# A change to a kernel

A Trainium2 kernel in raw Bass. Each change is traced through the code before it is run; then its result is given, and at the end why.

## The inputs

From the reference program:

~~~python
D_MODEL = 1024
BATCH = 1
SEQ = 512
DEPTH = 1
N_META = 16
EPS = 1e-6
NEG = -1e30
M_HEADS = 8
M_DQK = 64
M_DV = 128
M_CHUNK = 64
A_HEADS = 8
A_NOPE = 128
A_ROPE = 64
A_DV = 128
Q_LORA = 256
KV_LORA = 128
ROPE_THETA = 10000.0
Q_BLOCK = 128
N_EXPERTS = 32
TOP_K = 4
D_FF = 1024
SWIGLU_ALPHA = 1.702
SWIGLU_LIMIT = 7.0
MOE_BLOCK = 128
IN_SIZES = (M_HEADS * M_DQK, M_HEADS * M_DQK, M_HEADS * M_DV, M_HEADS * M_DV,
            2 * M_HEADS, 2 * M_HEADS, Q_LORA, KV_LORA, A_ROPE, 2 * D_MODEL)
D_IN = sum(IN_SIZES)
IN_OFFSETS = tuple(int(s) for s in np.cumsum(IN_SIZES)[:-1])
kernel_name = 'hybrid_mlstm_mla_moe_encoder'
_drawn_inputs = setup_inputs
def setup_inputs(seed: int = 0) -> dict:
    key = jax.random.key(seed)
    ks = jax.random.split(key, 22)
    f32 = jnp.float32
    def nrm(k, shape, scale):
        return jax.random.normal(k, shape, f32) * scale
    def gain(k, shape):
        return 1.0 + 0.02 * jax.random.normal(k, shape, f32)
    f_bias = jnp.linspace(3.0, 6.0, M_HEADS, dtype=f32)[None, None, :]
    return {
        'x': nrm(ks[0], (BATCH, SEQ, D_MODEL), 1.0),
        'meta_tokens': nrm(ks[1], (N_META, D_MODEL), 1.0),
        'norm_mix': gain(ks[2], (DEPTH, D_MODEL)),
        'w_in': nrm(ks[3], (DEPTH, D_MODEL, D_IN), D_MODEL ** -0.5),
        'm_b_i': nrm(ks[4], (DEPTH, 2, M_HEADS), 0.1),
        'm_b_f': f_bias + nrm(ks[5], (DEPTH, 2, M_HEADS), 0.1),
        'm_norm': gain(ks[6], (DEPTH, M_HEADS, M_DV)),
        'w_m_proj': nrm(ks[7], (DEPTH, M_HEADS * M_DV, D_MODEL), (M_HEADS * M_DV) ** -0.5),
        'a_w_uq': nrm(ks[8], (DEPTH, Q_LORA, A_HEADS, A_NOPE + A_ROPE), Q_LORA ** -0.5),
        'a_w_ukv': nrm(ks[9], (DEPTH, KV_LORA, A_HEADS, A_NOPE + A_DV), KV_LORA ** -0.5),
        'a_norm_q': gain(ks[10], (DEPTH, Q_LORA)),
        'a_norm_kv': gain(ks[11], (DEPTH, KV_LORA)),
        'w_a_proj': nrm(ks[12], (DEPTH, A_HEADS * A_DV, D_MODEL), (A_HEADS * A_DV) ** -0.5),
        'w_out': nrm(ks[13], (DEPTH, D_MODEL, D_MODEL), D_MODEL ** -0.5),
        'norm_ffn': gain(ks[14], (DEPTH, D_MODEL)),
        'w_router': nrm(ks[15], (DEPTH, D_MODEL, N_EXPERTS), D_MODEL ** -0.5),
        'b_router': nrm(ks[16], (DEPTH, N_EXPERTS), 0.01),
        'w1': nrm(ks[17], (DEPTH, N_EXPERTS, D_MODEL, 2 * D_FF), D_MODEL ** -0.5),
        'b1': nrm(ks[18], (DEPTH, N_EXPERTS, 2 * D_FF), 0.01),
        'w2': nrm(ks[19], (DEPTH, N_EXPERTS, D_FF, D_MODEL), D_FF ** -0.5),
        'b2': nrm(ks[20], (DEPTH, N_EXPERTS, D_MODEL), 0.01),
        'norm_final': gain(ks[21], (D_MODEL,)),
    }
def setup_inputs(seed=0):
    import zlib
    import numpy as np
    out = dict(_drawn_inputs(seed))
    spreads = {}
    factors = {'m_b_i': 22.425,
     'a_norm_q': 5.521,
     'a_norm_kv': 4.253,
     'b1': 21.918,
     'b2': 25.136,
     'norm_final': 7.527,
     'm_norm': 6.429,
     'norm_ffn': 2.782,
     'b_router': 3.472}
    for name, (base, spread) in spreads.items():
        noise = np.random.default_rng([zlib.crc32(name.encode()), seed]).standard_normal(out[name].shape)
        drawn = base * np.exp(spread * noise) if base else spread * noise
        out[name] = __import__('jax').numpy.asarray(drawn.astype(out[name].dtype))
    for name, factor in factors.items():
        out[name] = (out[name] * factor).astype(out[name].dtype)
    return out
~~~

## The kernel

This version passes the check below. Parts that the changes do not touch are left out, as marked.

~~~python
import numpy as np
from contextlib import ExitStack
import concourse.bass as bass
from concourse import mybir
F32 = mybir.dt.float32
BF16 = mybir.dt.bfloat16
I32 = mybir.dt.int32
ALU = mybir.AluOpType
ACT = mybir.ActivationFunctionType
AX = mybir.AxisListType
P = 128
D = 1024
KT = D // P
T = 512
META = 16
MT = T // P
TK = T + META
H = 8
PAIRS = H // 2
DQK, DV = 64, 128
NOPE, ROPE, ADV = 128, 64, 128
QL, KVL = 256, 128
E = 32
TOPK = 4
FF = 1024
BANK = 512
SLOT = 2048
SLOTS = 12
NEG = -1e30
EPS = 1e-6
C_Q, C_K, C_V, C_O = 0, 512, 1024, 2048
C_IF, C_CQ, C_CKV, C_KR, C_G = 3072, 3104, 3360, 3488, 3552
C_MISC = C_G - C_IF
CAP = 96
TT = CAP // 32
QR = D // 4
NQ = 18
MAXOVER = T * TOPK // (CAP + 1)
OVW = 24
SPARE = CAP
ROUND = 12582912.0
AT_H, AT_END = MT + 1, 2 * MT + 1
ACT_ML, DVE_ML, DVE_AT, DVE_MX = 24, 41, 21, 2
K_ID, K_ONE, K_MF, K_MB, K_US, K_IO, K_EPS, K_HALF, K_QTR, K_END = 0, 128, 256, 384, 512, 640, 672, 673, 674, 676
def constant_tables():
# ... lines 46 to 61 left out
    rope = np.stack([np.tile(cos, (4, 1)), np.concatenate([-sin, sin, -sin, sin])], 1)
# ... lines 63 to 69 left out
    def __init__(self, eng, sem, start=0, per=None):
        self.eng, self.sem, self.start, self.per, self.n = eng, sem, start, per, 0
    def did(self, ins):
        ins.then_inc(self.sem, 1)
        self.n += 1
    def settle(self):
        self.eng.wait_ge(self.sem, self.start + self.n)
    def alone(self, ins):
        self.did(ins)
        self.settle()
    def end(self):
        assert self.per is None or self.per == self.n, (self.per, self.n)
        return self.n
def program(nc, x, meta, norm_mix, w_in, m_b_i, m_b_f, m_norm, w_m_proj, w_uq, w_ukv, a_norm_q,
            a_norm_kv, w_a_proj, w_out, norm_ffn, w_router, b_router, w1, b1, w2, b2, norm_final,
            c_table, c_rope, c_pair, c_spare, out):
    with ExitStack() as ctx:
        build(ctx, nc, x, meta, norm_mix, w_in, m_b_i, m_b_f, m_norm, w_m_proj, w_uq, w_ukv,
              a_norm_q, a_norm_kv, w_a_proj, w_out, norm_ffn, w_router, b_router, w1, b1, w2, b2,
              norm_final, c_table, c_rope, c_pair, c_spare, out)
def build(ctx, nc, x, meta, norm_mix, w_in, m_b_i, m_b_f, m_norm, w_m_proj, w_uq, w_ukv, a_norm_q,
          a_norm_kv, w_a_proj, w_out, norm_ffn, w_router, b_router, w1, b1, w2, b2, norm_final,
          c_table, c_rope, c_pair, c_spare, out):
    def sb(name, cols, dt=F32, rows=P):
        return ctx.enter_context(nc.sbuf_tensor(name, [rows, cols], dt))
    def sem(name):
        return ctx.enter_context(nc.semaphore(name))
    def dram(name, shape, dt):
        return nc.dram_tensor(name, shape, dt, kind="Internal").ap()
    def view(t, at, *dims):
        n = 1
        for d in dims:
            n *= d
        v = t[:, at:at + n]
        if len(dims) == 2:
            v = v.rearrange("p (a b) -> p a b", a=dims[0])
        elif len(dims) == 3:
            v = v.rearrange("p (a b c) -> p a b c", a=dims[0], b=dims[1])
        return v
    ct = sb("ct", K_END)
    ident, ones = ct[:, K_ID:K_ID + P], ct[:, K_ONE:K_ONE + P]
    mask_f, mask_b = ct[:, K_MF:K_MF + P], ct[:, K_MB:K_MB + P]
    before = ct[:, K_US:K_US + P]
# ... lines 113 to 118 left out
    uT = view(uT_sb, 0, KT, TK)
    hm_sb = sb("hm_sb", H * T)
    hmT = view(hm_sb, 0, H, T)
# ... lines 122 to 131 left out
    def col(*dims):
        n = 1
        for d in dims:
            n *= d
        at_small[0] += n
        assert at_small[0] <= 1800, at_small
        return view(small, at_small[0] - n, *dims)
    g_mix = col(KT)
    g_q, g_kv = col(2), col(1)
    g_m = col(H)
# ... lines 142 to 147 left out
    g_pair = col(2)
# ... lines 149 to 152 left out
    PS = ctx.enter_context(nc.psum_tensor("PS", [P, 8, BANK], F32))
    m_dram = dram("m_dram", [64, T], F32)
    dve_steps, act_steps, pool_steps = sem("dve_steps"), sem("act_steps"), sem("pool_steps")
# ... lines 156 to 168 left out
    pe_q, pe_k, pe_v, pe_s, pe_o, pe_pv, pe_t = map(sem, ("pe_q", "pe_k", "pe_v", "pe_s", "pe_o", "pe_pv", "pe_t"))
    diag_ready, decay_ready, q_ready, k_ready, v_ready, s_used, oexp_ready, o_used = map(
        sem, ("diag_ready", "decay_ready", "q_ready", "k_ready", "v_ready", "s_used", "oexp_ready", "o_used"))
    pv_used, hss_ready, hrs_ready, h_ready, t_used = map(sem, ("pv_used", "hss_ready", "hrs_ready", "h_ready", "t_used"))
# ... lines 173 to 213 left out
    def slot(n):
        return n * SLOT
# ... lines 216 to 229 left out
    wv_s, wo_s = view(ring, slot(1), KT, 2 * DV), view(ring, slot(2), KT, 2 * DV)
    DEC = 9 * T
    def dec_f(hh, j):
        return view(ring, slot(3) + hh * DEC + j * T, T)
    def dec_b(hh, j):
        return view(ring, slot(3) + hh * DEC + (5 + j) * T, T)
    def diagonal(hh, d):
        at = slot(3) + hh * DEC + d * 5 * T
        return view(ring, at, MT, T + P)[:, :, 0:P]
    m_bc = view(ring, slot(8), 2, 2, T)
    v_sb = view(ring, slot(9), MT + 1, 2, DV + 1)
    qT, kT = view(ring, slot(10), T), view(ring, slot(10) + T, TK)
    o_sb = view(ring, slot(11), 2, T)
    h_sb = view(ring, slot(11) + 2 * T, 2, MT, DV)
# ... lines 244 to 286 left out
    CHUNK_SLOT = [0, 1, 2, 3, 8, 9, 10, 11, 4, 5, 6, 7]
# ... lines 288 to 291 left out
    def bank(b):
        return PS[:, b, :]
    def group(pe, out, pairs):
        for n, (w, r) in enumerate(pairs):
            last = nc.tensor.matmul(out, w, r, start=n == 0, stop=n == len(pairs) - 1)
        return last
    def passed(eng):
        eng.sem_inc(waits_passed, 1)
    def overflow(eng):
        eng.wait_ge(table_ready, 1)
        return eng.value_load(over_i[0:1, 2 * OVW:2 * OVW + 1], min_val=0, max_val=MAXOVER)
    block = ctx.enter_context(nc.Block())
    @block.sync
    def _(sp):
# ... lines 306 to 312 left out
        def load_ml(i, again):
            if again:
                sp.wait_ge(pe_k, i)
            sp.dma_start(wq_s, win[:, :, bass.ds(i * P + C_Q, P)]).then_inc(ml_w[0], 16)
            sp.dma_start(wk_s, win[:, :, bass.ds(i * P + C_K, P)]).then_inc(ml_w[0], 16)
            if again:
                sp.wait_ge(pe_v, i)
            sp.dma_start(wv_s, win[:, :, bass.ds(i * (2 * DV) + C_V, 2 * DV)]).then_inc(ml_w[1], 16)
            if again:
                sp.wait_ge(pe_o, i * 2)
            sp.dma_start(wo_s, win[:, :, bass.ds(i * (2 * DV) + C_O, 2 * DV)]).then_inc(ml_w[2], 16)
        load_ml(0, False)
        with sp.Fori(1, PAIRS) as i:
            load_ml(i, True)
        sp.wait_ge(pe_k, PAIRS)
        def load_at(i, again):
            if again:
                sp.wait_ge(pe_av2, i)
            for k in range(2):
                for c, w0, w in ((0, 0, NOPE), (2 * NOPE, NOPE, ROPE)):
                    sp.dma_start(w_q[:, k, c:c + 2 * w].rearrange("p (h n) -> p h n", h=2),
                                 wuq[:, k, bass.ds(i * 2, 2), w0:w0 + w]).then_inc(at_w, 16)
            sp.dma_start(w_kv, wukv[:, bass.ds(i * (2 * (NOPE + ADV)), 2 * (NOPE + ADV))]).then_inc(at_w, 16)
        load_at(0, False)
        with sp.Fori(1, PAIRS) as i:
            load_at(i, True)
        sp.wait_ge(t_used, H + 1)
        sp.dma_start(w_g[0], win[:, :, C_G:C_G + P]).then_inc(gx_w[0], 16)
        sp.dma_start(w_g[1], wmp[:, :, 0:P]).then_inc(gx_w[1], 16)
# ... lines 342 to 348 left out
        def load_w1(k, e):
            sp.dma_start(w1_c[k].rearrange("p c n -> p (c n)"),
                         w1v[:, bass.ds(e, 1), k, :].rearrange("p e n -> p (e n)")).then_inc(chunk_in[k], 16)
        def load_w2(c, e):
            sp.dma_start(w2_c[c], w2v[:, bass.ds(e, 1), 2 * c:2 * c + 2, :].rearrange("p e k n -> p (e k) n")).then_inc(chunk_in[8 + c], 16)
        def load_b1(n, e):
            for j in range(4):
                sp.dma_start(b1_bc[n][32 * j:32 * j + 32], b1_cols[bass.ds(e, 1), :, j, :].rearrange("e c n -> (e c) n").partition_broadcast(32)).then_inc(b1_in[n], 16)
        def load_up(i, n, e):
            for k in range(KT):
                if k < KT - 1:
                    sp.wait_ge(w1_used, i * (KT - 1) + (k + 2 - KT))
                else:
                    sp.wait_ge(pe_hid, i)
                load_w1(k, e)
                if k == 0:
                    load_b1(n, e)
        def load_down(i, e):
            for c in range(4):
                if c < 3:
                    sp.wait_ge(w2_used, i * 3 + (c - 2))
                else:
                    sp.wait_ge(pe_y, i)
                load_w2(c, e)
# ... lines 373 to 385 left out
        with sp.If(over > 0):
            with sp.Fori(0, over) as n:
# ... lines 388 to 390 left out
                for j in range(4):
                    sp.dma_start(tab_ov[32 * j:32 * j + 32], tab_by[:, bass.ds(first, TT), bass.ds(expert, 1), :].rearrange("p q e v -> p q (e v)")).then_inc(tabo_in, 16)
                load_up(n + E, 0, expert)
                load_down(n + E, expert)
# ... lines 395 to 403 left out
    def _(pool):
        st = Steps(pool, pool_steps)
        with nc.allow_non_contiguous_dma(reason="small vectors turned to columns"):
            pool.dma_start(g_mix, norm_mix.rearrange("(k p) -> p k", p=P)).then_inc(small_in, 16)
            pool.dma_start(g_q, a_norm_q.rearrange("(k p) -> p k", p=P)).then_inc(small_in, 16)
            pool.dma_start(g_kv, a_norm_kv.rearrange("(k p) -> p k", p=P)).then_inc(small_in, 16)
            pool.dma_start(g_m, m_norm.rearrange("h p -> p h")).then_inc(small_in, 16)
            st.alone(nc.gpsimd.memset(gate_bias, 0.0))
            for d in range(2):
# ... lines 413 to 436 left out
        pool.wait_ge(m_stored, 16)
        nc.gpsimd.memset(v_sb[:, :, :, DV:DV + 1], 1.0).then_inc(ones_ready, 1)
        with pool.Fori(0, PAIRS) as i:
            st = Steps(pool, pool_steps, i * 2 + base, 2)
# ... lines 441 to 444 left out
            for hh in range(2):
# ... lines 446 to 448 left out
                nc.gpsimd.tensor_tensor(hrs[:, hh, :], hrs[:, hh, :], half_bc, ALU.pow).then_inc(hrs_ready, 1)
            pool.wait_ge(decay_ready, i * 2 + 2)
            st.end()
        base += 2 * PAIRS
# ... lines 453 to 463 left out
        st = Steps(pool, pool_steps, base_p)
# ... lines 465 to 491 left out
        def gather(n, idx):
            for t in range(TT):
                pool.indirect_dma_start(out=xg[n][:, t, :], out_offset=None, in_=xt_dram,
                                        in_offset=bass.IndirectOffsetOnAxis(ap=idx[:, t:t + 1], axis=0)).then_inc(xg_in[n], 16)
        def add_rows(n, idx):
            for t in range(TT):
                pool.indirect_dma_start(out=acc_dram, out_offset=bass.IndirectOffsetOnAxis(ap=idx[:, t:t + 1], axis=0),
                                        in_=y_sb[n][:, t, :], in_offset=None, compute_op=ALU.add).then_inc(y_out[n], 16)
        def gather_expert(n, e, at, again=True):
            if again:
                pool.wait_ge(pe_tx, e * 2 - 2)
                passed(pool)
            nc.gpsimd.tensor_copy(idx_g[n].unsqueeze(2), idx4[:, :, bass.ds(e, 1)]).then_inc(idx_ready, 1)
            pool.wait_ge(idx_ready, at)
            passed(pool)
            gather(n, idx_g[n])
        def add_expert(n, e, at, again=True):
            pool.wait_ge(y_ready, e + 2)
            if again:
                pool.wait_ge(y_out[1 - n], (e + n) * 24)
            passed(pool)
            nc.gpsimd.tensor_copy(idx_s[n].unsqueeze(2), idx4[:, :, bass.ds(e, 1)]).then_inc(idx_ready, 1)
            pool.wait_ge(idx_ready, at)
            passed(pool)
            add_rows(n, idx_s[n])
# ... lines 517 to 544 left out
    def _(act):
        st = Steps(act, act_steps)
        for m in range(MT + 1):
            r = P if m < MT else META
            src = xs[:, m, :] if m < MT else meta_sb[0:META, :]
            act.wait_ge(x_tile_in[m], 16)
            act.wait_ge(sumsq_x, m)
            nc.scalar.activation(junk[0:r, 0:D], src, ACT.Square, accum_out=ss[0:r, m:m + 1]).then_inc(sumsq_x, 1)
        act.wait_ge(sumsq_x, MT + 1)
        act.wait_ge(minus_abs, 1)
        st.alone(nc.scalar.activation(g_tmp[64:128, :], g_tmp[64:128, :], ACT.Exp))
        nc.scalar.activation(g_tmp[64:128, :], g_tmp[64:128, :], ACT.Ln, bias=ct[64:128, K_ONE:K_ONE + 1]).then_inc(soft_ready, 1)
        act.wait_ge(m_ready, 1)
        nc.scalar.activation(g_tmp[0:64, :], g_tmp[0:64, :], ACT.Exp, scale=-1.0).then_inc(em_rows, 1)
        act.wait_ge(pe_cq, 1)
        for n in range(2):
            nc.scalar.activation(junk[:, n * T:(n + 1) * T], bank(6 + n), ACT.Square).then_inc(sq_ready, 1)
        act.wait_ge(pe_ckv, 1)
        nc.scalar.activation(junk[:, 2 * T:3 * T], bank(0), ACT.Square).then_inc(sq_ready, 1)
        act.wait_ge(if_used, 1)
        nc.scalar.activation(junk[:, 3 * T:3 * T + META], PS[:, 5, 16:32], ACT.Square).then_inc(sq_ready, 1)
        act.wait_ge(pe_sum, 1)
        nc.scalar.activation(root[:, 0:T], bank(3), ACT.Sqrt, scale=1.0 / QL, bias=eps_col).then_inc(root_ready, 1)
        act.wait_ge(pe_sum, 2)
        nc.scalar.activation(root[:, T:2 * T], bank(4), ACT.Sqrt, scale=1.0 / KVL, bias=eps_col).then_inc(root_ready, 1)
        act.wait_ge(pe_sum, 3)
        nc.scalar.activation(root[:, 2 * T:2 * T + META], PS[:, 3, 0:META], ACT.Sqrt, scale=1.0 / KVL, bias=eps_col).then_inc(root_ready, 1)
        act.wait_ge(gates_ready, 1)
        act.dma_start(m_dram[:, :], nm_nat[0:64, META:TK]).then_inc(m_stored, 16)
        base = st.end()
        with act.Fori(0, PAIRS) as i:
            st = Steps(act, act_steps, i * ACT_ML + base, ACT_ML)
            act.wait_ge(ml_m, i * 64 + 64)
            for hh in range(2):
                act.wait_ge(diag_ready, i * 16 + (8 * hh + 8))
                for j in range(MT - 1):
                    st.did(nc.scalar.activation(dec_f(hh, j)[:, (j + 1) * P:T], m_bc[:, hh, 0, (j + 1) * P:T], ACT.Exp, bias=a_pair[:, j, 0, hh:hh + 1]))
                for j in range(1, MT):
                    st.did(nc.scalar.activation(dec_b(hh, j)[:, 0:j * P], m_bc[:, hh, 1, 0:j * P], ACT.Exp, bias=a_pair[:, j, 1, hh:hh + 1]))
                st.did(nc.scalar.activation(dec_f(hh, MT)[0:META, :], m_bc[0:META, hh, 0, :], ACT.Exp, bias=a_pair[0:META, MT, 0, hh:hh + 1]))
                st.did(nc.scalar.activation(diagonal(hh, 0), diagonal(hh, 0), ACT.Exp))
                nc.scalar.activation(diagonal(hh, 1), diagonal(hh, 1), ACT.Exp).then_inc(decay_ready, 1)
                if hh == 0:
                    act.wait_ge(pe_q, i + 1)
                    nc.scalar.mul(qT, bank(0), DQK ** -0.5).then_inc(q_ready, 1)
            for hh in range(2):
                act.wait_ge(pe_o, i * 2 + (hh + 1))
                nc.scalar.activation(o_sb[:, hh, :], bank((7, 0)[hh]), ACT.Exp, scale=-1.0).then_inc(oexp_ready, 1)
                act.wait_ge(pv_used, i * 2 + (hh + 1))
                for m in range(MT):
                    st.alone(nc.scalar.activation(junk2[:, 0:DV], h_sb[:, hh, m, :], ACT.Square, accum_out=hss[:, hh, m:m + 1]))
                act.sem_inc(hss_ready, 1)
            act.wait_ge(t_used, i * 2 + 3)
            st.end()
        base += ACT_ML * PAIRS
        with act.Fori(0, PAIRS) as i:
            act.wait_ge(pe_aq, i * 2 + 1)
            for hh in range(2):
                nc.scalar.copy(qn[:, hh, :], bank(hh)).then_inc(aq_ready, 1)
            act.wait_ge(pe_ak, i + 1)
            for hh in range(2):
                nc.scalar.copy(kn[:, hh, 0:T], bank(4 + hh)).then_inc(ak_ready, 1)
            for n in range(2 * MT + 2):
                if n < 2 * MT:
                    act.wait_ge(max_ready, i * 8 + (n + 1))
                    if n >= 3:
                        act.wait_ge(pe_pt, i * 8 + (n - 2))
                    s2 = PS[:, 2 * (n % 2):2 * (n % 2) + 2, :].rearrange("p a b -> p (a b)")[:, 0:TK]
                    nc.scalar.activation(pr[:, n % 3, :], s2, ACT.Exp, bias=neg_max[:, n:n + 1], scale=(NOPE + ROPE) ** -0.5,
                                         accum_out=row_sum[:, n:n + 1]).then_inc(exp_ready, 1)
                if n > 1:
# ... lines 616 to 621 left out
        def gates(j, more):
            for n in range(4):
                act.wait_ge(pe_g, j * 4 + (n + 1))
                if n % 2 == 0:
                    act.wait_ge(mix_ready, j + 1)
                    nc.scalar.activation(sg[:, n // 2, :], bank(n), ACT.Sigmoid).then_inc(sig_ready, 1)
                if more:
                    src = (win, wmp, win, wap)[n]
                    at = (C_G, 0, C_G + D, 0)[n]
                    act.dma_start(w_g[n], src[:, :, bass.ds(j * P + (at + P), P)]).then_inc(gx_w[n], 16)
        with act.Fori(0, KT - 1) as j:
            gates(j, True)
        gates(KT - 1, False)
        st = Steps(act, act_steps, base)
# ... lines 636 to 644 left out
        act.wait_ge(ex_in, 1)
        nc.scalar.activation(ex, ex, ACT.Exp).then_inc(ex_ready, 1)
        act.wait_ge(pe_gT, 1)
        nc.scalar.copy(gT[0:E, :], PS[0:E, 2, :]).then_inc(gT_ready, 1)
        def turned_x(e, n):
            for h in range(2):
                act.wait_ge(pe_tx, e * 2 + (h + 1))
                nc.scalar.copy(xgT[n].rearrange("p (j h) (t c) -> p h t j c", h=2, t=TT)[:, h],
                               bank(3 + h)[:, 0:TT * P].rearrange("p (t j c) -> p t j c", t=TT, j=4)).then_inc(xgT_ready, 1)
        def turned_act(e):
            for h in range(2):
                act.wait_ge(pe_ta, e * 2 + (h + 1))
                nc.scalar.copy(actT.rearrange("p (j h) (t c) -> p h t j c", h=2, t=TT)[:, h],
                               bank(6 + h)[:, 0:TT * P].rearrange("p (t j c) -> p t j c", t=TT, j=4)).then_inc(actT_ready, 1)
        def sigmoid(e):
            act.wait_ge(g_ready, e + 1)
            nc.scalar.activation(s_sb, g_sb, ACT.Sigmoid, scale=1.702).then_inc(s_ready, 1)
        def y_rows(e, n, stored):
            act.wait_ge(pe_y, e + 1)
            if stored is not None:
                act.wait_ge(y_out[n], stored)
            nc.scalar.copy(y_sb[n], PS[:, 3:3 + TT, 0:QR]).then_inc(y_ready, 1)
# ... lines 667 to 673 left out
        for e in range(2):
# ... lines 675 to 677 left out
            y_rows(e, e, None)
        with act.Fori(1, E // 2 - 1) as i:
            for n in range(2):
                turned_act(i * 2 + n)
# ... lines 682 to 689 left out
        over = overflow(act)
        with act.If(over > 0):
            with act.Fori(0, over) as n:
                turned_x(n + E, 0)
                sigmoid(n + E)
# ... lines 695 to 697 left out
            act.wait_ge(x_tile_in[m], 32)
            act.wait_ge(sumsq_x, AT_END + m)
            nc.scalar.activation(sq_junk, xs[:, m, :], ACT.Square, accum_out=ss[:, m:m + 1]).then_inc(sumsq_x, 1)
    @block.vector
    def _(dve):
        st = Steps(dve, dve_steps)
        def scale(i, hh):
            dve.wait_ge(hrs_ready, i * 2 + (hh + 1))
            r = hrs[:, hh, :].unsqueeze(2).broadcast_to([P, MT, DV])
            nc.vector.tensor_tensor(h_sb[:, hh], h_sb[:, hh], r, ALU.mult).then_inc(h_ready, 1)
        def gated(i, hh):
            dve.wait_ge(pe_t, i * 2 + (hh + 1))
            nc.vector.scalar_tensor_tensor(hmT[:, bass.ds(i * 2 + hh, 1), :], bank(1 + hh).unsqueeze(1), g_pair[:, hh:hh + 1],
                                           o_sb[:, hh:hh + 1, :], ALU.mult, ALU.mult).then_inc(t_used, 1)
        def turned(m, g):
            c, w = (m * P, P) if m < MT else (T, META)
            src = bank(2 * (m % 2) + g)[:, 0:4 * w].rearrange("p (a b) -> p a b", a=4)
            gain = g_mix[:, 4 * g:4 * g + 4].unsqueeze(2).broadcast_to([P, 4, w])
            dve.wait_ge(pe_ut, 2 * m + g + 1)
            nc.vector.tensor_tensor(uT[:, 4 * g:4 * g + 4, c:c + w], src, gain, ALU.mult).then_inc(ut_ready, 1)
        for m in range(MT + 1):
            r = P if m < MT else META
            src = xs[:, m, :] if m < MT else meta_sb[0:META, :]
            dve.wait_ge(rstd_ready, m + 1)
            dve.wait_ge(x_tile_in[m], 16)
# ... lines 723 to 777 left out
        dve.sem_inc(low_used, 1)
        dve.wait_ge(pe_gt, 1)
        st.did(nc.vector.tensor_copy(a_col[:, 0:MT, :], bank(6)[:, 0:MT * 64].rearrange("p (a b) -> p a b", a=MT)))
        st.did(nc.vector.tensor_copy(a_col[0:META, MT, :], PS[0:META, 6, MT * 64:(MT + 1) * 64]))
        st.did(nc.vector.tensor_copy(em_col, bank(7)[:, 0:MT * 64].rearrange("p (a b) -> p a b", a=MT)))
        st.settle()
        dve.sem_inc(misc_done, 1)
        base = st.end()
        for s in (t_used, ao_ready, mix_ready):
            dve.sem_inc(s, 1)
        a_by = a_col.rearrange("p m (d g) -> p m d g", d=2)
        em_by = em_col.rearrange("p m (d g) -> p m d g", d=2)
        with dve.Fori(0, PAIRS) as i:
            st = Steps(dve, dve_steps, i * DVE_ML + base, DVE_ML)
            st.did(nc.vector.tensor_copy(a_pair[:, 0:MT], a_by[:, 0:MT, :, bass.ds(i * 2, 2)]))
            st.did(nc.vector.tensor_copy(a_pair[0:META, MT], a_by[0:META, MT, :, bass.ds(i * 2, 2)]))
            st.did(nc.vector.tensor_copy(em_pair, em_by[:, :, :, bass.ds(i * 2, 2)]))
            st.did(nc.vector.tensor_copy(g_pair, g_m[:, bass.ds(i * 2, 2)]))
            st.settle()
            dve.wait_ge(ml_m, i * 64 + 64)
            for hh in range(2):
                for d, msk in enumerate((mask_f, mask_b)):
                    for j in range(MT):
                        dst = (dec_f, dec_b)[d](hh, j)[:, j * P:(j + 1) * P]
                        nc.vector.scalar_tensor_tensor(dst, m_bc[:, hh, d, j * P:(j + 1) * P], a_pair[:, j, d, hh:hh + 1], msk,
                                                       ALU.add, ALU.min).then_inc(diag_ready, 1)
            dve.wait_ge(pe_k, i + 1)
            st.did(nc.vector.tensor_copy(kT[:, 0:T], bank(1)))
            nc.vector.tensor_copy(kT[:, T:TK], PS[:, 2, 0:META]).then_inc(k_ready, 1)
            dve.wait_ge(pe_v, i + 1)
            for n in range(2):
                st.did(nc.vector.tensor_copy(v_sb[:, 2 * n:2 * n + 2, :, 0:DV], bank(3 + n).rearrange("p (a b c) -> p a b c", a=2, b=2)))
            nc.vector.tensor_copy(v_sb[0:META, MT, :, 0:DV], PS[0:META, 2, 256:512].rearrange("p (b c) -> p b c", b=2)).then_inc(v_ready, 1)
            for hh in range(2):
                dve.wait_ge(decay_ready, i * 2 + (hh + 1))
                for j in range(MT + 1):
                    n = hh * (MT + 1) + j
                    dve.wait_ge(pe_s, i * 10 + (n + 1))
                    s = bank(5 + n % 2)
                    if j < MT:
                        f, b = dec_f(hh, j)[:, j * P:T], dec_b(hh, j)[:, 0:(j + 1) * P]
                        st.did(nc.vector.tensor_tensor(f, s[:, j * P:T], f, ALU.mult))
                        nc.vector.tensor_tensor(b, s[:, 0:(j + 1) * P], b, ALU.mult).then_inc(s_used, 1)
                    else:
                        f = dec_f(hh, j)[0:META, :]
                        nc.vector.tensor_tensor(f, s[0:META, :], f, ALU.mult).then_inc(s_used, 1)
            def output_gate(hh):
                dve.wait_ge(oexp_ready, i * 2 + (hh + 1))
                st.alone(nc.vector.tensor_scalar(o_sb[:, hh, :], o_sb[:, hh, :], 1.0, None, ALU.add))
                nc.vector.reciprocal(o_sb[:, hh, :], o_sb[:, hh, :]).then_inc(o_used, 1)
            output_gate(0)
            for hh in range(2):
                dve.wait_ge(pe_pv, i * 2 + (hh + 1))
                pv = PS[:, MT * hh:MT * (hh + 1), 0:2 * (DV + 1)].rearrange("p m (d c) -> p m d c", d=2)
                st.did(nc.vector.tensor_copy(rden[:, hh], pv[:, :, :, DV]))
                st.settle()
                st.alone(nc.vector.scalar_tensor_tensor(den[:, hh], rden[:, hh], -1.0, rden[:, hh], ALU.mult, ALU.max))
                st.alone(nc.vector.tensor_tensor(den[:, hh], den[:, hh], em_pair[:, :, :, hh], ALU.max))
                st.alone(nc.vector.reciprocal(rden[:, hh], den[:, hh]))
                for m in range(MT):
                    st.did(nc.vector.tensor_scalar(h_sb[:, hh, m, :], pv[:, m, 0, 0:DV], rden[:, hh, m, 0:1], None, ALU.mult))
                st.settle()
                for m in range(MT):
                    st.did(nc.vector.scalar_tensor_tensor(h_sb[:, hh, m, :], pv[:, m, 1, 0:DV], rden[:, hh, m, 1:2], h_sb[:, hh, m, :], ALU.mult, ALU.add))
                st.settle()
                dve.sem_inc(pv_used, 1)
                scale(i, hh)
            output_gate(1)
            dve.wait_ge(o_used, i * 2 + 2)
            for hh in range(2):
                gated(i, hh)
            dve.wait_ge(t_used, i * 2 + 3)
            st.end()
        base += DVE_ML * PAIRS
        dve.wait_ge(spare_zeroed, 32)
        with dve.Fori(0, PAIRS) as i:
            st = Steps(dve, dve_steps, i * DVE_AT + base, DVE_AT)
            dve.wait_ge(pe_aq, i * 2 + 2)
            st.did(nc.vector.tensor_tensor(r_tmp[:, 0, :], bank(2), cos[:, 0:T], ALU.mult))
            st.did(nc.vector.tensor_tensor(r_tmp[:, 1, :], bank(3), sin[:, 0:T], ALU.mult))
            st.settle()
            nc.vector.tensor_tensor(qr, r_tmp[:, 0, :], r_tmp[:, 1, :], ALU.add).then_inc(ar_ready, 1)
            dve.wait_ge(pe_av, i + 1)
            st.did(nc.vector.tensor_copy(kn[:, :, T:TK], PS[:, 6, 0:2 * META].rearrange("p (a b) -> p a b", a=2)))
            st.did(nc.vector.tensor_copy(va[:, 0:2, :], bank(7).rearrange("p (a b) -> p a b", a=2)))
            st.did(nc.vector.tensor_copy(va[0:META, MT, :], PS[0:META, 6, 256:512]))
            dve.wait_ge(pe_av2, i + 1)
            nc.vector.tensor_copy(va[:, 2:4, :], bank(0).rearrange("p (a b) -> p a b", a=2)).then_inc(av_ready, 1)
            for n in range(2 * MT + 4):
# ... lines 867 to 879 left out
                if n in (MT + 3, 2 * MT + 3):
                        hh = (n - MT - 3) // MT
                        dve.wait_ge(pe_ao, i * 2 + (hh + 1))
                        nc.vector.tensor_copy(attT[:, bass.ds(i * 2 + hh, 1), :], bank(7).unsqueeze(1)).then_inc(ao_ready, 1)
            dve.wait_ge(ao_ready, i * 2 + 3)
            st.end()
        base += DVE_AT * PAIRS
        with dve.Fori(0, KT) as j:
# ... lines 888 to 893 left out
            st.alone(nc.vector.tensor_tensor(sg[:, 1, :], bank(3), sg[:, 1, :], ALU.mult))
            nc.vector.tensor_tensor(mixT[:, bass.ds(j, 1), :], mix_tmp.unsqueeze(1), sg[:, 1:2, :], ALU.add).then_inc(mix_ready, 1)
            st.end()
        base += DVE_MX * KT
        st = Steps(dve, dve_steps, base)
# ... lines 899 to 909 left out
        def over_m(v):
            return v.unsqueeze(2).broadcast_to([P, MT, E])
        def over_t(v):
            return v.unsqueeze(1).broadcast_to([P, MT, E])
        V = nc.vector
# ... lines 915 to 1010 left out
    def _(pe):
        pe.wait_ge(const_in, 16)
        for m in range(MT + 1):
            r = P if m < MT else META
            pe.wait_ge(un_ready, m + 1)
            for g in range(2):
# ... lines 1017 to 1020 left out
                last.then_inc(pe_ut, 1)
        def with_u(out, w, c0=0, c1=T):
            return group(pe, out, [(w[:, k], uT[:, k, c0:c1]) for k in range(KT)])
        pe.wait_ge(ut_ready, 2 * (MT + 1))
        pe.wait_ge(pad_ready, 1)
        c0 = C_CKV - C_IF
        with_u(PS[:, 5, 0:16], w_if, T, TK)
        with_u(PS[:, 5, 16:32], w_misc[:, :, c0:c0 + P], T, TK)
        for n in range(2):
            with_u(PS[:, 5, 32 + 16 * n:48 + 16 * n], w_kr[:, n], T, TK)
        with_u(bank(4), w_if).then_inc(pe_if, 1)
        c0 = C_CQ - C_IF
        for n in range(2):
            last = with_u(bank(6 + n), w_misc[:, :, c0 + n * P:c0 + (n + 1) * P])
        last.then_inc(pe_cq, 1)
        c0 = C_CKV - C_IF
        with_u(bank(0), w_misc[:, :, c0:c0 + P]).then_inc(pe_ckv, 1)
        pe.wait_ge(sq_ready, 2)
        group(pe, bank(3), [(ones, junk[:, n * T:(n + 1) * T]) for n in range(2)]).then_inc(pe_sum, 1)
        with_u(bank(1), w_kr[:, 0])
        pe.wait_ge(sq_ready, 4)
        pe.wait_ge(if_used, 1)
        group(pe, bank(4), [(ones, junk[:, 2 * T:3 * T])]).then_inc(pe_sum, 1)
        pe.wait_ge(root_ready, 1)
        group(pe, PS[:, 3, 0:META], [(ones, junk[:, 3 * T:3 * T + META])]).then_inc(pe_sum, 1)
        with_u(bank(2), w_kr[:, 1]).then_inc(pe_kr, 1)
        pe.wait_ge(gates_ready, 1)
        pe.wait_ge(low_used, 1)
        for m in range(MT):
            nc.tensor.transpose(PS[:, 6, m * 64:(m + 1) * 64], a_nat[0:64, META + m * P:META + (m + 1) * P], ident[0:64, 0:64])
            nc.tensor.transpose(PS[:, 7, m * 64:(m + 1) * 64], em_nat[0:64, META + m * P:META + (m + 1) * P], ident[0:64, 0:64])
        nc.tensor.transpose(PS[0:META, 6, MT * 64:(MT + 1) * 64], a_nat[0:64, 0:META], ident[0:64, 0:64]).then_inc(pe_gt, 1)
        pe.wait_ge(misc_done, 1)
        pe.wait_ge(ones_ready, 1)
        with pe.Fori(0, PAIRS) as i:
            pe.wait_ge(ml_w[0], i * 32 + 32)
            with_u(bank(0), wq_s).then_inc(pe_q, 1)
            pe.wait_ge(t_used, i * 2 + 1)
            with_u(bank(1), wk_s)
            with_u(PS[:, 2, 0:META], wk_s, T, TK).then_inc(pe_k, 1)
            pe.wait_ge(ml_w[1], i * 16 + 16)
            for m in range(MT):
                group(pe, PS[:, 3 + m // 2, (m % 2) * 256:(m % 2 + 1) * 256], [(uT[:, k, m * P:(m + 1) * P], wv_s[:, k, :]) for k in range(KT)])
            pe.wait_ge(k_ready, i + 1)
            group(pe, PS[0:META, 2, 256:512], [(uT[:, k, T:TK], wv_s[:, k, :]) for k in range(KT)]).then_inc(pe_v, 1)
            pe.wait_ge(q_ready, i + 1)
            for hh in range(2):
                for j in range(MT + 1):
                    n = hh * (MT + 1) + j
                    if n >= 2:
                        pe.wait_ge(s_used, i * 10 + (n - 1))
                    r = P if j < MT else META
                    h0 = DQK * hh
                    if j == MT:
                        passed(pe)
                    nc.tensor.matmul(PS[0:r, 5 + n % 2, :], kT[h0:h0 + DQK, j * P:j * P + r], qT[h0:h0 + DQK, :], start=True, stop=True).then_inc(pe_s, 1)
            pe.wait_ge(ml_w[2], i * 16 + 16)
            with_u(bank(7), wo_s[:, :, 0:DV]).then_inc(pe_o, 1)
            pe.wait_ge(v_ready, i + 1)
            for hh in range(2):
                if hh == 1:
                    pe.wait_ge(oexp_ready, i * 2 + 1)
                pe.wait_ge(s_used, i * 10 + 5 * (hh + 1))
                for m in range(MT):
                    c = slice(m * P, (m + 1) * P)
                    fwd = [(dec_f(hh, j)[:, c], v_sb[:, j, hh, :]) for j in range(m + 1)] + [(dec_f(hh, MT)[0:META, c], v_sb[0:META, MT, hh, :])]
                    bwd = [(dec_b(hh, j)[:, c], v_sb[:, j, hh, :]) for j in range(m, MT)]
                    group(pe, PS[:, MT * hh + m, 0:DV + 1], fwd)
                    last = group(pe, PS[:, MT * hh + m, DV + 1:2 * (DV + 1)], bwd)
                last.then_inc(pe_pv, 1)
            pe.wait_ge(pv_used, i * 2 + 1)
            with_u(bank(0), wo_s[:, :, DV:2 * DV]).then_inc(pe_o, 1)
            for hh in range(2):
                if hh == 1:
                    pe.wait_ge(oexp_ready, i * 2 + 2)
                pe.wait_ge(h_ready, i * 2 + (hh + 1))
                for m in range(MT):
                    last = nc.tensor.transpose(PS[:, 1 + hh, m * P:(m + 1) * P], h_sb[:, hh, m, :], ident)
                last.then_inc(pe_t, 1)
        pe.wait_ge(t_used, H + 1)
        with pe.Fori(0, PAIRS) as i:
            pe.wait_ge(swap_ready, i * 4 + 4)
            pe.wait_ge(ao_ready, i * 2 + 1)
            for hh in range(2):
                last = group(pe, bank(hh), [(w_q[:, k, hh * NOPE:(hh + 1) * NOPE], cqT[:, k, :]) for k in range(2)])
            last.then_inc(pe_aq, 1)
            group(pe, bank(2), [(w_q[:, k, 2 * NOPE:2 * (NOPE + ROPE)], cqT[:, k, :]) for k in range(2)])
            group(pe, bank(3), [(w_swap[:, k], cqT[:, k, :]) for k in range(2)]).then_inc(pe_aq, 1)
            for hh in range(2):
                wk = w_kv[:, hh * (NOPE + ADV):hh * (NOPE + ADV) + NOPE]
                group(pe, bank(4 + hh), [(wk, ckvT[:, 0:T])])
                last = group(pe, PS[:, 6, hh * META:(hh + 1) * META], [(wk, ckvT[:, T:TK])])
            last.then_inc(pe_ak, 1)
            wv = w_kv.rearrange("p (h c) -> p h c", h=2)[:, :, NOPE:NOPE + ADV]
            for m in range(2):
                group(pe, PS[:, 7, m * 256:(m + 1) * 256], [(ckvT[:, m * P:(m + 1) * P], wv)])
            group(pe, PS[0:META, 6, 256:512], [(ckvT[:, T:TK], wv)]).then_inc(pe_av, 1)
            pe.wait_ge(aq_ready, i * 2 + 2)
            for m in range(2, 4):
                last = group(pe, PS[:, 0, (m - 2) * 256:(m - 1) * 256], [(ckvT[:, m * P:(m + 1) * P], wv)])
            last.then_inc(pe_av2, 1)
            pe.wait_ge(ar_ready, i + 1)
            pe.wait_ge(ak_ready, i * 2 + 2)
            pe.wait_ge(av_ready, i + 1)
            for n in range(2 * MT + 3):
                if n < 2 * MT:
                    hh, m = n // MT, n % MT
                    if n >= 2:
                        pe.wait_ge(exp_ready, i * 8 + (n - 1))
                    h0 = ROPE * hh
                    for b, c, w in ((2 * (n % 2), 0, T), (2 * (n % 2) + 1, T, META)):
                        last = group(pe, PS[:, b, 0:w], [(qn[:, hh, m * P:(m + 1) * P], kn[:, hh, c:c + w]),
                                                         (qr[h0:h0 + ROPE, m * P:(m + 1) * P], krT[h0:h0 + ROPE, c:c + w])])
                    last.then_inc(pe_sc, 1)
                if n in (MT + 2, 2 * MT + 2):
# ... lines 1136 to 1141 left out
                    vs.append((va[0:META, MT, hh * ADV:(hh + 1) * ADV], prT[0:META, MT, :]))
                    group(pe, bank(7), vs).then_inc(pe_ao, 1)
                if 1 < n < 2 * MT + 2:
                    k, hh, m = n - 2, (n - 2) // MT, (n - 2) % MT
# ... lines 1146 to 1150 left out
                    for j in range(MT):
                        nc.tensor.transpose(PS[:, 4 + k % 2, j * P:(j + 1) * P], pr[:, k % 3, j * P:(j + 1) * P], ident)
                    nc.tensor.transpose(PS[0:META, 6, m * P:(m + 1) * P], pr[:, k % 3, T:TK], ident).then_inc(pe_pt, 1)
        pe.wait_ge(ao_ready, H + 1)
        with pe.Fori(0, KT) as j:
            for n in range(4):
# ... lines 1157 to 1161 left out
                src = (uT[:, :, 0:T], hmT, uT[:, :, 0:T], attT)[n]
                group(pe, bank(n), [(w_g[n][:, k], src[:, k, :]) for k in range(KT)]).then_inc(pe_g, 1)
        pe.wait_ge(mix_ready, KT + 1)
        pe.wait_ge(wo_in, 16)
        for m in range(MT):
            for c in range(2):
                group(pe, bank(2 * m + c), [(mixT[:, k, m * P:(m + 1) * P], w_o[:, k, c * BANK:(c + 1) * BANK]) for k in range(KT)]).then_inc(pe_h, 1)
        for m in range(MT):
            pe.wait_ge(xt_ready, m + 1)
# ... lines 1171 to 1182 left out
        for m in range(MT):
            group(pe, PS[:, 1, m * E:(m + 1) * E], [(ones, sel[:, n, :]) for n in range(m)] + [(before, sel[:, m, :])])
        group(pe, PS[:, 1, MT * E:(MT + 1) * E], [(ones, sel[:, n, :]) for n in range(MT)]).then_inc(pe_pos, 1)
        pe.wait_ge(g_all_ready, 1)
        for m in range(MT):
# ... lines 1188 to 1190 left out
        def turn_x(e, n, gathers):
            pe.wait_ge(xg_in[n], gathers)
            for h in range(2):
                for t in range(TT):
                    last = nc.tensor.transpose(PS[:, 3 + h, t * P:(t + 1) * P], xg[n][:, t, h * P:(h + 1) * P], ident)
                last.then_inc(pe_tx, 1)
        def turn_act(e):
            pe.wait_ge(act_ready, e * TT + TT)
            for h in range(2):
                for t in range(TT):
                    last = nc.tensor.transpose(PS[:, 6 + h, t * P:(t + 1) * P], act_sb[:, t, h * P:(h + 1) * P], ident)
                last.then_inc(pe_ta, 1)
        def up_start(e):
            pe.wait_ge(xgT_ready, e * 2 + 2)
            passed(pe)
        def up(e, n, k):
            pe.wait_ge(chunk_in[k], e * 16 + 16)
            for t in range(TT):
                for j in range(4):
                    last = nc.tensor.matmul(PS[32 * j:32 * j + 32, t, :].rearrange("p (c n) -> p c n", c=2), xgT[n][:, k, 32 * t:32 * t + 32],
                                            w1_c[k][:, :, j * QR:(j + 1) * QR], start=k == 0, stop=k == KT - 1)
            last.then_inc(pe_hid if k == KT - 1 else w1_used, 1)
        def down(e):
            pe.wait_ge(actT_ready, e * 2 + 2)
            pe.wait_ge(y_ready, e + 1)
            for k in range(KT):
                if k % 2 == 0:
                    pe.wait_ge(chunk_in[8 + k // 2], e * 16 + 16)
                for t in range(TT):
                    for j in range(4):
                        last = nc.tensor.matmul(PS[32 * j:32 * j + 32, 3 + t, 0:QR], actT[:, k, 32 * t:32 * t + 32],
                                                w2_c[k // 2][:, k % 2, j * QR:(j + 1) * QR], start=k == 0, stop=k == KT - 1)
                if k % 2 == 1:
                    last.then_inc(pe_y if k == KT - 1 else w2_used, 1)
        TURN = 4
        def step(e, n, gathers):
# ... lines 1227 to 1270 left out
_CORE = ["norm_mix", "w_in", "m_b_i", "m_b_f", "m_norm", "w_m_proj", "a_w_uq", "a_w_ukv", "a_norm_q",
         "a_norm_kv", "w_a_proj", "w_out", "norm_ffn", "w_router", "b_router", "w1", "b1", "w2", "b2"]
def kernel(**inputs):
# ... lines 1274 to 1281 left out
    args = [nc.dram_tensor(f"in_{n}", a.shape, mybir.dt.from_np(a.dtype), kind="ExternalInput").ap() for n, a in arrays.items()]
    out = nc.dram_tensor("out_dram", (T, D), F32, kind="ExternalOutput").ap()
# ... lines 1284 to 1287 left out
~~~

## The check

Each version is built for the chip and then run in the instruction-level simulator with its race detector on. The run must end, and the outputs must be finite and agree with the reference within bounds. A version can fail by a data race, a semaphore race, a deadlock, NaN or inf, wrong values, a read of memory that it has not written, or a refusal by the build. The simulator fills memory that was never written with NaN and refuses most reads of bytes that still belong to an earlier tile.

## Change 1, to the kernel above

~~~diff
--- before.py
+++ after.py
@@ -572,7 +572,7 @@
         act.wait_ge(gates_ready, 1)
         act.dma_start(m_dram[:, :], nm_nat[0:64, META:TK]).then_inc(m_stored, 16)
         base = st.end()
-        with act.Fori(0, PAIRS) as i:
+        def ml_pair(i, before):
             st = Steps(act, act_steps, i * ACT_ML + base, ACT_ML)
             act.wait_ge(ml_m, i * 64 + 64)
             for hh in range(2):
@@ -587,15 +587,20 @@
                 if hh == 0:
                     act.wait_ge(pe_q, i + 1)
                     nc.scalar.mul(qT, bank(0), DQK ** -0.5).then_inc(q_ready, 1)
+            if before:
+                act.wait_ge(t_used, i * 2 + 1)
             for hh in range(2):
                 act.wait_ge(pe_o, i * 2 + (hh + 1))
-                nc.scalar.activation(o_sb[:, hh, :], bank((7, 0)[hh]), ACT.Exp, scale=-1.0).then_inc(oexp_ready, 1)
+                nc.scalar.activation(o_sb[:, hh, :], bank(7 - hh), ACT.Exp, scale=-1.0).then_inc(oexp_ready, 1)
+            for hh in range(2):
                 act.wait_ge(pv_used, i * 2 + (hh + 1))
                 for m in range(MT):
                     st.alone(nc.scalar.activation(junk2[:, 0:DV], h_sb[:, hh, m, :], ACT.Square, accum_out=hss[:, hh, m:m + 1]))
                 act.sem_inc(hss_ready, 1)
-            act.wait_ge(t_used, i * 2 + 3)
             st.end()
+        ml_pair(0, False)
+        with act.Fori(1, PAIRS) as i:
+            ml_pair(i, True)
         base += ACT_ML * PAIRS
         with act.Fori(0, PAIRS) as i:
             act.wait_ge(pe_aq, i * 2 + 1)
@@ -707,7 +712,7 @@
             nc.vector.tensor_tensor(h_sb[:, hh], h_sb[:, hh], r, ALU.mult).then_inc(h_ready, 1)
         def gated(i, hh):
             dve.wait_ge(pe_t, i * 2 + (hh + 1))
-            nc.vector.scalar_tensor_tensor(hmT[:, bass.ds(i * 2 + hh, 1), :], bank(1 + hh).unsqueeze(1), g_pair[:, hh:hh + 1],
+            nc.vector.scalar_tensor_tensor(hmT[:, bass.ds(i * 2 + hh, 1), :], bank(5 + hh).unsqueeze(1), g_pair[:, hh:hh + 1],
                                            o_sb[:, hh:hh + 1, :], ALU.mult, ALU.mult).then_inc(t_used, 1)
         def turned(m, g):
             c, w = (m * P, P) if m < MT else (T, META)
@@ -787,12 +792,11 @@
             dve.sem_inc(s, 1)
         a_by = a_col.rearrange("p m (d g) -> p m d g", d=2)
         em_by = em_col.rearrange("p m (d g) -> p m d g", d=2)
-        with dve.Fori(0, PAIRS) as i:
+        def ml_pair(i, before):
             st = Steps(dve, dve_steps, i * DVE_ML + base, DVE_ML)
             st.did(nc.vector.tensor_copy(a_pair[:, 0:MT], a_by[:, 0:MT, :, bass.ds(i * 2, 2)]))
             st.did(nc.vector.tensor_copy(a_pair[0:META, MT], a_by[0:META, MT, :, bass.ds(i * 2, 2)]))
             st.did(nc.vector.tensor_copy(em_pair, em_by[:, :, :, bass.ds(i * 2, 2)]))
-            st.did(nc.vector.tensor_copy(g_pair, g_m[:, bass.ds(i * 2, 2)]))
             st.settle()
             dve.wait_ge(ml_m, i * 64 + 64)
             for hh in range(2):
@@ -804,16 +808,20 @@
             dve.wait_ge(pe_k, i + 1)
             st.did(nc.vector.tensor_copy(kT[:, 0:T], bank(1)))
             nc.vector.tensor_copy(kT[:, T:TK], PS[:, 2, 0:META]).then_inc(k_ready, 1)
+            if before:
+                for hh in range(2):
+                    gated(i - 1, hh)
+                dve.wait_ge(t_used, i * 2 + 1)
+            st.did(nc.vector.tensor_copy(g_pair, g_m[:, bass.ds(i * 2, 2)]))
             dve.wait_ge(pe_v, i + 1)
             for n in range(2):
                 st.did(nc.vector.tensor_copy(v_sb[:, 2 * n:2 * n + 2, :, 0:DV], bank(3 + n).rearrange("p (a b c) -> p a b c", a=2, b=2)))
             nc.vector.tensor_copy(v_sb[0:META, MT, :, 0:DV], PS[0:META, 2, 256:512].rearrange("p (b c) -> p b c", b=2)).then_inc(v_ready, 1)
-            for hh in range(2):
-                dve.wait_ge(decay_ready, i * 2 + (hh + 1))
-                for j in range(MT + 1):
-                    n = hh * (MT + 1) + j
-                    dve.wait_ge(pe_s, i * 10 + (n + 1))
-                    s = bank(5 + n % 2)
+            dve.wait_ge(decay_ready, i * 2 + 2)
+            for j in range(MT + 1):
+                for hh in range(2):
+                    dve.wait_ge(pe_s, i * 10 + (2 * j + hh + 1))
+                    s = bank(2 * (j % 3) + hh)
                     if j < MT:
                         f, b = dec_f(hh, j)[:, j * P:T], dec_b(hh, j)[:, 0:(j + 1) * P]
                         st.did(nc.vector.tensor_tensor(f, s[:, j * P:T], f, ALU.mult))
@@ -825,7 +833,8 @@
                 dve.wait_ge(oexp_ready, i * 2 + (hh + 1))
                 st.alone(nc.vector.tensor_scalar(o_sb[:, hh, :], o_sb[:, hh, :], 1.0, None, ALU.add))
                 nc.vector.reciprocal(o_sb[:, hh, :], o_sb[:, hh, :]).then_inc(o_used, 1)
-            output_gate(0)
+            for hh in range(2):
+                output_gate(hh)
             for hh in range(2):
                 dve.wait_ge(pe_pv, i * 2 + (hh + 1))
                 pv = PS[:, MT * hh:MT * (hh + 1), 0:2 * (DV + 1)].rearrange("p m (d c) -> p m d c", d=2)
@@ -842,12 +851,14 @@
                 st.settle()
                 dve.sem_inc(pv_used, 1)
                 scale(i, hh)
-            output_gate(1)
             dve.wait_ge(o_used, i * 2 + 2)
-            for hh in range(2):
-                gated(i, hh)
-            dve.wait_ge(t_used, i * 2 + 3)
             st.end()
+        ml_pair(0, False)
+        with dve.Fori(1, PAIRS) as i:
+            ml_pair(i, True)
+        for hh in range(2):
+            gated(PAIRS - 1, hh)
+        dve.wait_ge(t_used, H + 1)
         base += DVE_ML * PAIRS
         dve.wait_ge(spare_zeroed, 32)
         with dve.Fori(0, PAIRS) as i:
@@ -1052,35 +1063,51 @@
         nc.tensor.transpose(PS[0:META, 6, MT * 64:(MT + 1) * 64], a_nat[0:64, 0:META], ident[0:64, 0:64]).then_inc(pe_gt, 1)
         pe.wait_ge(misc_done, 1)
         pe.wait_ge(ones_ready, 1)
-        with pe.Fori(0, PAIRS) as i:
+        def turn_h(i):
+            for hh in range(2):
+                pe.wait_ge(h_ready, i * 2 + (hh + 1))
+                for m in range(MT):
+                    last = nc.tensor.transpose(PS[:, 5 + hh, m * P:(m + 1) * P], h_sb[:, hh, m, :], ident)
+                last.then_inc(pe_t, 1)
+        def scores(i, j):
+            r = P if j < MT else META
+            if j == MT:
+                passed(pe)
+            for hh in range(2):
+                h0 = DQK * hh
+                nc.tensor.matmul(PS[0:r, 2 * (j % 3) + hh, :], kT[h0:h0 + DQK, j * P:j * P + r], qT[h0:h0 + DQK, :], start=True, stop=True).then_inc(pe_s, 1)
+        def ml_pair(i, before):
             pe.wait_ge(ml_w[0], i * 32 + 32)
+            if before:
+                pe.wait_ge(pv_used, i * 2 - 1)
             with_u(bank(0), wq_s).then_inc(pe_q, 1)
-            pe.wait_ge(t_used, i * 2 + 1)
             with_u(bank(1), wk_s)
             with_u(PS[:, 2, 0:META], wk_s, T, TK).then_inc(pe_k, 1)
+            if before:
+                turn_h(i - 1)
             pe.wait_ge(ml_w[1], i * 16 + 16)
             for m in range(MT):
                 group(pe, PS[:, 3 + m // 2, (m % 2) * 256:(m % 2 + 1) * 256], [(uT[:, k, m * P:(m + 1) * P], wv_s[:, k, :]) for k in range(KT)])
             pe.wait_ge(k_ready, i + 1)
             group(pe, PS[0:META, 2, 256:512], [(uT[:, k, T:TK], wv_s[:, k, :]) for k in range(KT)]).then_inc(pe_v, 1)
             pe.wait_ge(q_ready, i + 1)
-            for hh in range(2):
-                for j in range(MT + 1):
-                    n = hh * (MT + 1) + j
-                    if n >= 2:
-                        pe.wait_ge(s_used, i * 10 + (n - 1))
-                    r = P if j < MT else META
-                    h0 = DQK * hh
-                    if j == MT:
-                        passed(pe)
-                    nc.tensor.matmul(PS[0:r, 5 + n % 2, :], kT[h0:h0 + DQK, j * P:j * P + r], qT[h0:h0 + DQK, :], start=True, stop=True).then_inc(pe_s, 1)
+            scores(i, 0)
             pe.wait_ge(ml_w[2], i * 16 + 16)
             with_u(bank(7), wo_s[:, :, 0:DV]).then_inc(pe_o, 1)
             pe.wait_ge(v_ready, i + 1)
+            scores(i, 1)
+            if before:
+                pe.wait_ge(t_used, i * 2 + 1)
+            scores(i, 2)
+            pe.wait_ge(s_used, i * 10 + 2)
+            scores(i, 3)
+            group(pe, bank(6), [(wo_s[:, k, DV:2 * DV], uT[:, k, 0:T]) for k in range(KT)]).then_inc(pe_o, 1)
+            pe.wait_ge(s_used, i * 10 + 4)
+            scores(i, 4)
+            pe.wait_ge(s_used, i * 10 + 10)
             for hh in range(2):
                 if hh == 1:
-                    pe.wait_ge(oexp_ready, i * 2 + 1)
-                pe.wait_ge(s_used, i * 10 + 5 * (hh + 1))
+                    pe.wait_ge(oexp_ready, i * 2 + 2)
                 for m in range(MT):
                     c = slice(m * P, (m + 1) * P)
                     fwd = [(dec_f(hh, j)[:, c], v_sb[:, j, hh, :]) for j in range(m + 1)] + [(dec_f(hh, MT)[0:META, c], v_sb[0:META, MT, hh, :])]
@@ -1088,15 +1115,10 @@
                     group(pe, PS[:, MT * hh + m, 0:DV + 1], fwd)
                     last = group(pe, PS[:, MT * hh + m, DV + 1:2 * (DV + 1)], bwd)
                 last.then_inc(pe_pv, 1)
-            pe.wait_ge(pv_used, i * 2 + 1)
-            with_u(bank(0), wo_s[:, :, DV:2 * DV]).then_inc(pe_o, 1)
-            for hh in range(2):
-                if hh == 1:
-                    pe.wait_ge(oexp_ready, i * 2 + 2)
-                pe.wait_ge(h_ready, i * 2 + (hh + 1))
-                for m in range(MT):
-                    last = nc.tensor.transpose(PS[:, 1 + hh, m * P:(m + 1) * P], h_sb[:, hh, m, :], ident)
-                last.then_inc(pe_t, 1)
+        ml_pair(0, False)
+        with pe.Fori(1, PAIRS) as i:
+            ml_pair(i, True)
+        turn_h(PAIRS - 1)
         pe.wait_ge(t_used, H + 1)
         with pe.Fori(0, PAIRS) as i:
             pe.wait_ge(swap_ready, i * 4 + 4)
~~~

### Trace

1. Hunks in order.
 - ACT: the pair loop becomes `ml_pair`, called once with 0 and then looped over 1..3. A `t_used` wait moves from the end to before the `o_sb` write, the second exp reads bank 6 instead of bank 0, and the squares get their own loop.
 - DVE `gated`: reads bank `5 + hh` instead of `1 + hh`.
 - DVE pair: `gated(i - 1, hh)` now runs after the kT copies, and the `g_pair` copy moves after it. Score products run j outer, hh inner, from bank `2 * (j % 3) + hh`. Both output gates come before the PV reads. The last `gated` calls follow the loop.
 - PE: `turn_h` transposes into bank `5 + hh`, delayed by one pair. `scores` uses banks 0 to 5, and the second output projection goes to bank 6. The last `turn_h(PAIRS - 1)` follows the loop.

2. Step counts. ACT per pair: 2 × (3 + 3 + 1 + 1) = 16 `did` plus 8 `alone` gives 24 = `ACT_ML`. DVE per pair: 4 pair copies, 1 kT, 2 v, 8 products, 2 gates, and per hh 1 + 3 + 4 + 4 = 12, so 24. The sum is 41 = `DVE_ML`. The moved `g_pair` copy keeps the total.

3. Scores. PE issues (j, hh) with one `pe_s` each, and DVE waits `i * 10 + (2 * j + hh + 1)`: 1, 2, ..., 10 for i = 0, 31..40 for i = 3. The orders agree. Banks are j=0: 0,1; j=1: 2,3; j=2: 4,5; j=3: 0,1; j=4: 2,3. Is each free?
 - Banks 0 and 1 at j=0: `q_ready` covers the ACT read of bank 0. `k_ready` sits on the DVE copy after the one that reads bank 1; VectorE is a strict FIFO.
 - Banks 2, 3 and 4 held k meta and v; `v_ready` is waited before `scores(i, 1)`.
 - Bank 5 at j=2: `t_used >= i * 2 + 1` means both `gated(i - 1)` reads are finished. `t_used` starts at 1 and gains 2 per pair: 3 for i = 1, 7 for i = 3.
 - j=3 waits `s_used >= i * 10 + 2`, j=4 waits `i * 10 + 4`. These are the products of j=0 and j=1.
 Each reuse has its wait.

4. Output projection. Bank 7 is written after `turn_h(i - 1)`, whose hh=1 part waits `h_ready >= 2i`. DVE raises that after reading all of banks 4 to 7 for PV hh=1, so bank 7 is free. Bank 6 is written after the `t_used` wait, so `gated(i - 1, 1)` has read it. ACT reads `bank(7 - hh)`: 7 then 6, matching. ACT's rewrite of `o_sb` waits `t_used >= i * 2 + 1`, after `gated(i - 1)` used the old gate. Before PV hh=1 fills banks 4 to 7, PE waits `oexp_ready >= i * 2 + 2`, which covers 7 and 6.

5. SBUF reuse across pairs.
 - dec tables: DVE has waited `pe_pv >= 2i` in the previous pair before writing new diagonals, and ACT waits `diag_ready` behind them.
 - `v_sb`: the same `pe_pv` wait covers its readers.
 - `h_sb`: new values are written after `pe_pv` of pair i, which PE issues behind `turn_h(i - 1)`; `pe_t` was also waited in `gated`.
 - `g_pair`: rewritten after `t_used >= i * 2 + 1`, and read only by the next pair's `gated`. Its settle comes with the later `alone` steps.
 - `wo_s`: SP reloads after `pe_o >= i * 2`, and the second `pe_o` is the last read.

6. Could the new order deadlock? For i = 1, PE waits `pv_used >= 1`, writes q and k, then `turn_h(0)` waits `h_ready` 1 and 2. DVE raises both in pair 0, behind `pe_pv` 1 and 2, already issued. DVE then waits `pe_k >= 2` and reaches `gated(0, ...)`, which needs `pe_t` 1 and 2. PE waits `k_ready >= 2`, raised before `gated`. ACT waits `pe_q`, then `t_used >= 3`, then `pe_o`, and nothing before `t_used` needs the exps. At the end DVE waits `t_used >= 9`: 1 + 8. No cycle.

7. Banks at the head of a pair. `pe.wait_ge(pv_used, i * 2 - 1)` is reached when hh=0 of pair i - 1 has been read. PV hh=0 uses banks `MT * hh + m` = 0..3; q, k and k meta go to 0, 1, 2. Covered, while hh=1 in banks 4..7 may still be unread.

8. `turn_h` is next and targets exactly that half. For hh=0 it has `pe.wait_ge(h_ready, i * 2 + (hh + 1))`, then `nc.tensor.transpose(PS[:, 5 + hh, ...])`, so bank 5. Who else holds bank 5? PV hh=1, m=1: `group(pe, PS[:, MT * hh + m, 0:DV + 1], fwd)` with 4 + 1 = 5. DVE reads it through `pv = PS[:, MT * hh:MT * (hh + 1), ...]`, first the `rden` copy, then the `h_sb` multiplies and adds.

9. Does h_ready for hh=0 imply that the hh=1 reads are finished? DVE order in one pair is: wait `pe_pv` 2i+1, read banks 0..3, `pv_used` to 2i+1, `scale(i, 0)` raising `h_ready` to 2i+1, and only then wait `pe_pv` 2i+2 and read banks 4..7. So `h_ready >= 2i + 1` comes before the reads of bank 5. ACT and Pool give nothing extra: the ACT squares for hh=0 wait `pv_used` 2i+1. The `pv_used` wait of step 7 is also only the hh=0 value.

10. The last trip, i = 3: after PV hh=1 in banks 4..7, PE leaves the loop for `turn_h(3)` at once. It waits `h_ready >= 7` and writes 512 columns of bank 5. DVE, having raised `h_ready` to 7, starts its `rden` copy over banks 4..7 at the same moment. No semaphore stands between them. Even were PE slower, nothing would order the pair. For i = 1 the q and k matmuls lie between, which is time and not order; `turn_h(0)` waits `h_ready >= 1`.

11. Was this safe before? The old transposes went to banks 1 and 2, both in the hh=0 half, so `h_ready` for hh=0 implied those banks were read. The bank change breaks that relation. Bank 6 for hh=1 is fine, since `h_ready >= 2i + 2` follows all hh=1 reads.

12. Consequence: a TensorE write against a VectorE read in one bank on all quadrants, with nothing ordering them. The Trainium skill, in the PSUM page, says two engines on the same bank and quadrant at once raise a collision and that colliding readers mostly get wrong data. A transpose landing first would also replace PV hh=1, m=1, giving wrong values in `h_sb`.

13. Weighing. Counts, scores, gates, SBUF reuse and progress all close. The bank 5 overwrite is missing an ordering on every pair and is tightest after the last one. Wrong values are a possible follow-on, but the race detector should report the unordered access first. The forecast is a data race on PSUM bank 5.

Verdict before the run: it fails with a data race (chance of passing: 4 in 100).

### Result

The version failed with a data race.

~~~text
PsumBankConflict: PSUM bank conflict (core 0): PE WRITE(PS) and the earlier DVE READ(PS) both use PSUM bank 5, partitions 0-31, and nothing orders them: the earlier instruction is DVE instruction #128 and engine PE is only synchronized with DVE instructions through #118.
Prior Instruction I-1952 : DVE TensorScalarPtr out=[dt.float32@ring_set+24192:[[24576, 128], [1, 128]]] in=[dt.float32@PS_set+2689:[[4096, 128], [1, 128]], dt.float32@small_set+677:[[1800, 128], [1, 1]], dt.float32@ring_set+24192:[[24576, 128], [1, 128]]] op0=AluOpType.mult reverse0=False op1=AluOpType.add reverse1=False apply_transpose=False is_tensor_scalar_addr=False is_scalar_tensor_tensor=True is_tensor_tensor_scan=False negate_second_output=False  update:S[dve_steps]++1
Current Instruction I-3105 :  PE Matmult wait:S[h_ready]>=R[PE_tmp_3102] out=[dt.float32@PS_set+2560:[[4096, 128], [1, 128]]] in=[dt.float32@ct_set:[[676, 128], [1, 128]], dt.float32@ring_set+23552:[[24576, 128], [1, 128]]] start_tensor_calc=True stop_tensor_calc=True is_transpose=True tile_size=(128, 128) tile_position=(0, 0) 
~~~

## Trying a fix

Steps 8 to 10 found this. The PE WRITE at 2560 is `turn_h` for hh=0 into bank 5; the DVE READ at 2689 is the hh=1, m=1 backward add, #128, while `h_ready` covers DVE only through #118. PE must wait for `h_ready` of hh=1 first.

~~~diff
--- before.py
+++ after.py
@@ -1066,5 +1066,5 @@
         def turn_h(i):
             for hh in range(2):
-                pe.wait_ge(h_ready, i * 2 + (hh + 1))
+                pe.wait_ge(h_ready, i * 2 + 2)
                 for m in range(MT):
                     last = nc.tensor.transpose(PS[:, 5 + hh, m * P:(m + 1) * P], h_sb[:, hh, m, :], ident)
~~~

`scale(i, 1)` raises `h_ready` to 2i + 2 only after the settled reads of banks 4 to 7, so both transposes now follow them. DVE reaches that increment without `pe_t`, and ACT and Pool likely need only `pv_used` and `hss_ready`, so no cycle appears. No step count changes. The remaining risk is a later fault that this one hid, for instance around the single `passed(pe)` per pair or a left-out wait. Chance of passing: 88 in 100.

The patched version passed the check.

The pass confirms the missing order; the patched version was not run on a chip. It cures the race but over-orders: the reads are settled at `pv_used` 2i + 2, while the hh=0 transposes now also wait for `scale(i, 1)`, whose result they do not read, so "must" is too strong. "without `pe_t`" holds only for the `pe_t` of the same pair: from the second pair on, DVE first waits in `gated(i - 1, hh)` for the `pe_t` of the pair before. "likely need only" guesses at left-out Pool lines; ACT's squares also follow `pe_o`.

## Why change 1 failed

The rule, from the message, is that uses of one bank by two engines on the same partitions must be ordered. The passing kernel transposed into `PS[:, 1 + hh, ...]`, banks 1 and 2 of the hh=0 half, so the same wait implied that those reads were finished. The fault can show on a chip too: the Trainium skill's PSUM page says such a collision raises an error and mostly gives the reader wrong data.

The trace in hindsight. The forecast was right, by the right cause. Step 9 decided it: `h_ready` for hh=0 comes "before the reads of bank 5". Steps 8 and 11 supply the bank number and the protection lost with the old banks. Step 10 dwells on the last trip, while the blamed wait takes its value from a register, `R[PE_tmp_3102]`, so the reported site is likely the call inside the loop; step 13 had already said that the ordering is missing on every pair. The patched version passed, so the simulator found no further fault in the counts, score banks, SBUF reuse and progress of steps 2 to 7. Wrong values, named as a follow-on in step 12, were not run separately.

To carry over. When a PSUM output moves to another bank, find the other engines' last uses of the new bank before it, and their next uses after it, and check that a wait orders each; here a semaphore raised after the hh=0 half said nothing about the hh=1 half.
